# A change to a kernel

A Trainium2 kernel in raw Bass. Each change is traced through the code before it is run; then its result is given, and at the end why.

## The inputs

From the reference program:

~~~python
D_MODEL = 2048
BATCH = 1
SEQ = 512
DEPTH = 1
DEC_BATCH = 8
DEC_SEQ = 8
PAST_LEN = 4096
PAGE_SIZE = 128
D_MIX = D_MODEL
HEAD_DIM = 128
A_WIDTH = D_MIX // 2
A_HEADS = A_WIDTH // HEAD_DIM
B_WIDTH = D_MIX - A_WIDTH
B_GROUPS = B_WIDTH // HEAD_DIM
CHUNK = 128
CONV_W = 3
D_FF = ((8 * D_MODEL) // 3 + 255) // 256 * 256
IN_COLS = 2 * A_WIDTH + 3 * B_WIDTH
EPS = 1e-6
kernel_name = "hybrid_chunk_sgu_shortconv_convffn_step"
_drawn_inputs = setup_inputs
def setup_inputs(seed: int = 0) -> dict:
    key = jax.random.key(seed)
    ks = jax.random.split(key, 24)
    f32 = jnp.float32
    nrm = lambda k, s, sc=1.0: (jax.random.normal(k, s, f32) * sc)
    gain = lambda k, s: 1.0 + 0.1 * jax.random.normal(k, s, f32)
    return {
        "x_prompt": nrm(ks[0], (BATCH, SEQ, D_MODEL)),
        "x_sample": nrm(ks[1], (DEC_BATCH, DEC_SEQ, D_MODEL)),
        "state_conv_mix": nrm(ks[2], (DEPTH, DEC_BATCH, CONV_W - 1, B_WIDTH)),
        "state_conv_ffn": nrm(ks[3], (DEPTH, DEC_BATCH, CONV_W - 1, D_FF)),
        "norm_mix_g": gain(ks[4], (DEPTH, D_MODEL)),
        "w_in": nrm(ks[5], (DEPTH, D_MODEL, IN_COLS), D_MODEL ** -0.5),
        "sgu_norm_g": gain(ks[6], (DEPTH, A_WIDTH)),
        "w_s": nrm(ks[7], (DEPTH, A_HEADS, CHUNK, CHUNK), CHUNK ** -0.5),
        "b_s": gain(ks[8], (DEPTH, A_HEADS, CHUNK)),
        "conv_mix_w": nrm(ks[9], (DEPTH, CONV_W, B_WIDTH), CONV_W ** -0.5),
        "conv_mix_b": nrm(ks[10], (DEPTH, B_WIDTH), 0.01),
        "out_norm_a_g": gain(ks[11], (DEPTH, A_WIDTH)),
        "out_norm_b_g": gain(ks[12], (DEPTH, B_WIDTH)),
        "w_out": nrm(ks[13], (DEPTH, D_MIX, D_MODEL), D_MIX ** -0.5),
        "norm_ffn_g": gain(ks[14], (DEPTH, D_MODEL)),
        "w_gate": nrm(ks[15], (DEPTH, D_MODEL, D_FF), D_MODEL ** -0.5),
        "w_up": nrm(ks[16], (DEPTH, D_MODEL, D_FF), D_MODEL ** -0.5),
        "conv_ffn_w": nrm(ks[17], (DEPTH, CONV_W, D_FF), CONV_W ** -0.5),
        "conv_ffn_b": nrm(ks[18], (DEPTH, D_FF), 0.01),
        "w_down": nrm(ks[19], (DEPTH, D_FF, D_MODEL), D_FF ** -0.5),
        "final_norm_g": gain(ks[20], (D_MODEL,)),
    }
def setup_inputs(seed=0):
    import zlib
    import numpy as np
    out = dict(_drawn_inputs(seed))
    spreads = {}
    factors = {'conv_mix_b': 8.0, 'conv_ffn_b': 8.0}
    for name, (base, spread) in spreads.items():
        noise = np.random.default_rng([zlib.crc32(name.encode()), seed]).standard_normal(out[name].shape)
        drawn = base * np.exp(spread * noise) if base else spread * noise
        out[name] = __import__('jax').numpy.asarray(drawn.astype(out[name].dtype))
    for name, factor in factors.items():
        out[name] = (out[name] * factor).astype(out[name].dtype)
    return out
~~~

## The kernel

This version passes the check below. Parts that the changes do not touch are left out, as marked.

~~~python
from contextlib import ExitStack
import concourse.bass as bass
from concourse import mybir
F32 = mybir.dt.float32
F32R = mybir.dt.float32r
ALU = mybir.AluOpType
ACT = mybir.ActivationFunctionType
ds = bass.ds
P = 128
def build_layer(nc, x_prompt, x_sample, state_conv_mix, state_conv_ffn, norm_mix_g, w_in, sgu_norm_g,
                w_s, b_s, conv_mix_w, conv_mix_b, out_norm_a_g, out_norm_b_g, w_out, norm_ffn_g,
                w_gate, w_up, conv_ffn_w, conv_ffn_b, w_down, final_norm_g,
# ... lines 13 to 16 left out
    FF = w_gate.shape[2]
# ... lines 18 to 21 left out
    HALF = T // 2
# ... lines 23 to 25 left out
    FT = FF // P
    PK = KT // 2
    PJ = KT // 2
    STD = 4
    PAIRS = FT // 2
    VISITS = KT // 2
    CHUNKS = ((0, 3), (3, 3), (6, 4), (10, 4), (14, 4), (18, 4))
    LAST_V = VISITS * (len(CHUNKS) - 1)
    X2_CHUNK = 2
    JM = 4
# ... lines 36 to 39 left out
    NQ = 7
    N_LAST = N0 + NQ * (FT - STD - 1)
    D0 = N0 + NQ * (FT - STD)
# ... lines 43 to 47 left out
    with ctx:
# ... lines 49 to 56 left out
        def sb(name, shape, dt=F32, at=None):
            n = 4
            for s in shape[1:]:
                n *= s
            n = -(-n // 32) * 32
            off = place[0] if at is None else at
            if at is None:
                place[0] += n
                assert place[0] <= base + ARENA, (name, place[0] - base)
            return nc.alloc_sbuf_tensor_at(name, shape, dt, offset=off)
# ... lines 67 to 69 left out
        h_at = place[0]
# ... lines 71 to 92 left out
        FORM = 2 * PJ * HALF * 4
# ... lines 94 to 96 left out
        raw = sb("raw", [P, 2, PK, P])
# ... lines 98 to 128 left out
        rows_end = place[0] + ROWS * FT * 4
# ... lines 130 to 135 left out
        hq = sb("hq", [P, 4, 2, PJ, HALF], F32R, at=h_at)
        tq = sb("tq", [P, 2, 2, PJ, HALF], F32R, at=n_at)
        raw_c = sb("raw_c", [P, PK, P], at=h_at + 2 * FORM)
        raw_d = sb("raw_d", [P, PK, P], at=h_at + 2 * FORM + 4096)
        raw_e = sb("raw_e", [P, PK, P], at=h_at + 2 * FORM + 8192)
# ... lines 141 to 147 stand in the diff
        dw_hi = sb("dw_hi", [P, 4, JM, P], F32R, at=w_hi_at)
        dw_lo = sb("dw_lo", [P, 4, JM, P], F32R, at=w_lo_at)
        down_s = sb("down_s", [P, 2, JM, P], at=w_lo_at + 8192)
        down_s0 = sb("down_s0", [P, 3, P], at=h_at + 2 * FORM + 14336)
        assert 2 * FORM + 14336 + 3 * P * 4 <= 2 * FORM + 17280 and len(slots) * SLOT == 6 * FORM
        out_nat = sb("out_nat", [P, TB + 1, DM], at=h_at + 4 * SLOT)
# ... lines 154 to 174 left out
        raw_landed = [sem(f"raw_landed{i}") for i in range(2)]
        hi_ready = sem("hi_ready")
        lo_ready = sem("lo_ready")
        piece_done = sem("piece_done")
        down_landed = [sem(f"down_landed{i}") for i in range(2)]
        form_landed = [sem(f"form_landed{i}") for i in range(12)]
        s13_ready = sem("s13_ready")
# ... lines 182 to 186 left out
        bank_read = sem("bank_read")
        b12_read = sem("b12_read")
        c_landed = sem("c_landed")
        d_landed = sem("d_landed")
        sum_done = sem("sum_done")
# ... lines 192 to 288 left out
        act_scratch = nc.dram_tensor("act_scratch", [P, NQ * PAIRS * T], F32).ap()
        act_forms = act_scratch.rearrange("p (t j s) -> p t j s", t=NQ, j=PAIRS)
# ... lines 291 to 295 left out
        def down_sum(v):
            n = visit(v)[1]
            return down_s0[:, 0:n] if v == 0 else down_s[:, v % 2, 0:n]
        def down_form(v, k):
            n = visit(v)[1]
# ... lines 301 to 307 stand in the diff
        def act_round(r):
            return ((ue[:, 0:2, :], slice(0, 2)), (ue[:, 0:5:4, :], slice(2, 5, 2)),
                    (ue[:, 1:3, :], slice(3, 7, 3)), (ue[:, 0:1, :], slice(5, 6)))[r]
        def first_piece(i, u):
            return i * (4 * NQ) + (N0 - 4 * NQ + NQ * u)
        def banks(v):
            if v < LAST_V:
                b = 4 * (v % 2)
                return b, b + 1, b + 2, b + 3
            a, c, d = ((0, 2, 3), (2, 3, 0), (3, 0, 2))[(v - LAST_V) % 3]
# ... lines 318 to 320 left out
        def _(sp):
            def load(q, c, src, first=False):
                if not first:
                    sp.wait_ge(lo_ready, q - 1)
# ... lines 325 to 327 left out
                sp.dma_start(dst, src).then_inc(raw_landed[c % 2], 16)
# ... lines 329 to 335 left out
            sp.dma_start(vec_nat[0:KT, :], norm_mix_g[0].rearrange("(t c) -> t c", c=P)).then_inc(gain_landed, 16)
            for tb in range(TB + 1):
                if tb < TB:
                    sp.dma_start(x_nat[tb][:, :], xp[tb * P:(tb + 1) * P, :]).then_inc(xnat_landed[tb], 16)
                else:
                    sp.dma_start(x_nat[tb][0:SAMP, :], xs).then_inc(xnat_landed[tb], 16)
# ... lines 342 to 361 left out
            def quad_loads(i, u, first=False):
                n, f = first_piece(i, u), i * 4 + u
                def part(w, e, dst, landed):
                    sp.dma_start(dst, wpart(w, f, e)).then_inc(landed, 16)
                if first:
                    sp.wait_ge(lo_ready, n - 1)
                    part(w_gate, 0, raw[:, 0], raw_landed[0])
                    sp.wait_ge(b12_read, 1)
                    part(w_up, 0, raw_c[:, :, :], c_landed)
                    part(w_up, 1, raw_d[:, :, :], d_landed)
                    sp.wait_ge(lo_ready, n)
# ... lines 373 to 385 stand in the diff
                for u in range(4):
                    quad_loads(i, u)
            for v in range(VISITS * len(CHUNKS)):
# ... lines 389 to 396 stand in the diff
            for n, tb in enumerate((1, 3)):
                sp.wait_ge(out_a, n + 1)
                sp.dma_start(y_prompt[0][tb * P:(tb + 1) * P, :], out_nat[:, tb, :]).then_inc(stored_sp, 16)
            sp.wait_ge(rows_out, 5 * 16)
            sp.wait_ge(v_out[0], 16 * HEADS // 2)
            sp.wait_ge(v_out[1], 16 * HEADS // 2)
            sp.wait_ge(stored_sp, 2 * 16)
            sp.wait_ge(stored, 3 * 16)
        @block.gpsimd
        def _(pool):
# ... lines 407 to 552 left out
            def load_form(k, *free):
                f0, n = CHUNKS[k // NQ]
                pool.wait_ge(*free)
                g.dma_start(slots[k % 12][:, 0:n].bitcast(F32).rearrange("p j s t -> p (j s t)"),
                            act_forms[:, k % NQ, f0:f0 + n, :].rearrange("p j s -> p (j s)")
                            ).then_inc(form_landed[k % 12], 16)
            def add_x2(n, v):
                pool.wait_ge(bank_read, 4 * v + 4)
                g.dma_start(X[:, 2 * n:2 * n + 2, :].rearrange("p k t -> p (k t)"),
                            x2_scratch[:, 2 * n * T:(2 * n + 2) * T], accum_op=ALU.add).then_inc(x_back[n], 16)
            def sums13(v):
# ... lines 564 to 569 stand in the diff
                pool.wait_ge(ready, v + 1)
                xt = X[:, j, half * HALF:(half + 1) * HALF]
                g.tensor_tensor(xt, xt, snaps[:, n, :], ALU.add).then_inc(snap_added, 1)
            def fin_sum(j):
                pool.wait_ge(fsq_ready, j + 1)
                pool.wait_ge(facc_done, j + 1)
# ... lines 576 to 591 stand in the diff
                    g.dma_start(rows[0:5 * P, :].rearrange("(n p) c -> p n c", p=P), ffn_stage[:, 1:6, :]).then_inc(rows_out, 16)
# ... lines 593 to 599 stand in the diff
                    pool.wait_ge(x_back[gv], 16)
                if v >= VISITS:
                    pool.wait_ge(bank_read, 4 * (v - VISITS) + 4)
                    snap_add(v, 0, p1_snap, 2 * gv, 0)
                if v > LAST_V:
# ... lines 605 to 607 left out
                if v + 1 < VISITS * len(CHUNKS):
                    sums13(v + 1)
# ... lines 610 to 639 left out
        def _(act):
# ... lines 641 to 818 left out
            def act_hi(j, r, first=False):
# ... lines 820 to 832 left out
                else:
                    last = isinstance(j, int) and j == PAIRS - 1
                    act.wait_ge(act_stored, j * 48 + 16 * (r + 1 - (r == 3 and not last)))
                a.activation(st[:, :, 0, :], act_round(r)[0], ACT.Copy).then_inc(acthi_ready, 1)
            def a_landed(i, u):
                return i * 64 + (u * 16 + 16 * (G0 // 2 + 2 * STD + 1) - 64)
            def cd_landed(i, u):
                return i * 64 + (u * 16 + 16 - 64)
            def sums(i, u, k):
                return i * 16 + (u * 4 + k - 16)
            def form_hi(i, u, t):
# ... lines 844 to 857 stand in the diff
                    js = slice(4 * h, 4 * h + 4)
                    act.wait_ge(t_sub, subs - 1 + h)
                    a.activation(dst(js), x(js), ACT.Copy).then_inc(t_hi, 1)
            def std_quad(q):
# ... lines 862 to 866 left out
                else:
                    if q == STD - 1:
# ... lines 869 to 898 left out
                elif q == 2:
                    act.wait_ge(t_lo, 6)
                    t_form_hi(lambda js: xqr(js, 0, 1), lambda js: xq(js, 1, 0), 8)
            for q in range(STD):
                std_quad(q)
            def quad(i, u, prev=True, last=False):
                q = i * 4 + u
                j = i * 2 + (-1, 0, 0, 1)[u]
                n = first_piece(i, u)
                b = 4 * (u % 2)
                nxt = (i, u + 1) if u < 3 else (i + 1, 0)
# ... lines 910 to 922 stand in the diff
                a.activation(up_sum[:, HALF:T], ps[:, b + 1, 0:HALF], ACT.Copy).then_inc(s5_done, 1)
# ... lines 924 to 927 left out
                act.wait_ge(c11_done, q - (STD - 1))
                a.activation(snap[:, :], ps[:, b, 0:HALF], ACT.Copy).then_inc(s2_done, 1)
                tap2_ffn(q)
                if last:
# ... lines 932 to 959 left out
            def bank_snap(v, n, k, bank, done):
                act.wait_ge(piece_done, D0 + NQ * v + k + 1)
                if v > VISITS:
                    act.wait_ge(snap_added, 3 * (v - 1 - VISITS) + n + 1)
                elif v >= 1:
                    act.wait_ge(bank_read, 4 * (v - 1) + (1, 4, 2)[n])
                a.activation(snaps[:, n, :], ps[:, bank, 0:HALF], ACT.Copy).then_inc(done, 1)
            def last_tile(j, read):
                act.wait_ge(bank_read, read)
# ... lines 969 to 977 left out
            for v in range(VISITS * len(CHUNKS)):
                gv, m = v % VISITS, NQ * v
# ... lines 980 to 985 left out
                if v > LAST_V:
                    last_tile(2 * gv - 1, 4 * v)
# ... lines 988 to 996 stand in the diff
                    down_hi(m + 7)
                    down_hi(m + 8)
                if v >= LAST_V:
# ... lines 1000 to 1013 left out
        def _(dve):
# ... lines 1015 to 1017 left out
            def split_lo(q, c):
                dve.wait_ge(hi_ready, q + 1)
                v.tensor_tensor(w_lo[:, c % 4], raw[:, c % 2], w_hi[:, c % 4].bitcast(F32),
                                ALU.subtract).then_inc(lo_ready, 1)
# ... lines 1022 to 1032 left out
            def x_lo(u):
# ... lines 1034 to 1037 left out
                v.tensor_tensor(h_lo[at], xg_of(kq, n), h_hi[at].bitcast(F32), ALU.subtract).then_inc(xlo_ready, 1)
# ... lines 1039 to 1269 left out
            def act_lo(j, r):
                st = act_stage(j, r)[0]
                dve.wait_ge(acthi_ready, j * 4 + (r + 1))
                v.tensor_tensor(st[:, :, 1, :], act_round(r)[0], st[:, :, 0, :].bitcast(F32),
                                ALU.subtract).then_inc(act_ready, 1)
            def act_t1(j):
                dve.wait_ge(act_prod, j * 2 + 1)
                v.tensor_tensor(ue[:, 1, :], ue[:, 2, :], ue[:, 0, :], ALU.subtract).then_inc(act_sub, 1)
            def act_t32(j):
                dve.wait_ge(act_prod, j * 2 + 2)
                v.tensor_tensor(ue[:, 2, :], ue[:, 4, :], ue[:, 2, :], ALU.subtract).then_inc(act_sub, 1)
                v.tensor_tensor(ue[:, 1, :], ue[:, 4, :], ue[:, 1, :], ALU.subtract).then_inc(act_sub, 1)
            def act_t4(j):
                dve.wait_ge(act_sub, j * 4 + 3)
                dve.wait_ge(act_ready, j * 4 + 2)
                v.tensor_tensor(ue[:, 0, :], ue[:, 1, :], ue[:, 0, :], ALU.subtract).then_inc(act_sub, 1)
            def t_form(dst, in0, in1, done):
                for h in range(2):
# ... lines 1288 to 1291 left out
                    v.tensor_tensor(dst(js), in0(js), in1(js), ALU.subtract).then_inc(done, 1)
            t_count = [0]
            def form_lo(i, u, t):
                n = first_piece(i, u) + t
                c = (N0 + NQ * u + t) % 4
                dve.wait_ge(hi_ready, n + 1)
                v.tensor_tensor(w_lo[:, c], quad_form(t), w_hi[:, c].bitcast(F32), ALU.subtract).then_inc(lo_ready, 1)
            def cd_landed(i, u):
                return i * 64 + (u * 16 + 16 - 64)
            def sums(i, u, k):
                return i * 16 + (u * 4 + k - 16)
            def sum1(i, u):
                dve.wait_ge(c_landed, cd_landed(i, u))
                dve.wait_ge(d_landed, cd_landed(i, u))
# ... lines 1306 to 1318 stand in the diff
                n = G0 + 4 * q
                if q < STD - 1:
                    split2_lo(n + 4, 0)
                else:
                    form_lo(1, 0, 0)
                    sum1(1, 0)
# ... lines 1325 to 1331 stand in the diff
                    act_lo(0, 2)
                    t_form(lambda js: xqr(js, 1, 1), lambda js: xq(js, 0, 1), lambda js: xqr(js, 0, 0).bitcast(F32), t_lo)
# ... lines 1334 to 1345 left out
                    act_t32(q // 2)
                if q < STD - 1:
# ... lines 1348 to 1353 stand in the diff
                if q == 0:
                    t_form(lambda js: xq(js, 0, 0), lambda js: xq(js, 0, 1), lambda js: xq(js, 0, 0), t_sub)
                    t_form(lambda js: tq[:, 0, 1, js], lambda js: xq(js, 0, 0), lambda js: tq[:, 0, 0, js].bitcast(F32), t_lo)
                    dve.wait_ge(t_lo, 2)
                    t_form(lambda js: xq(js, 0, 0), lambda js: xq(js, 1, 1), lambda js: xq(js, 0, 0), t_sub)
                elif q == 1:
# ... lines 1360 to 1362 left out
                elif q == 2:
                    t_form(lambda js: xqr(js, 1, 0), lambda js: xq(js, 1, 0), lambda js: xqr(js, 0, 1).bitcast(F32), t_lo)
            sum4(1, 0)
            def up2(q, n, b):
                dve.wait_ge(piece_done, n)
                dve.wait_ge(s5_done, q - (STD - 1))
                v.tensor_tensor(up_sum[:, HALF:T], ps[:, b, 0:HALF], up_sum[:, HALF:T], ALU.add)
            def c21(q, b):
                dve.wait_ge(s4_done, q - (STD - 1))
                v.tensor_tensor(up_sum[:, 0:HALF], ps[:, b, 0:HALF], up_sum[:, 0:HALF], ALU.subtract).then_inc(quad_read, 1)
            def times_gate(q, j, odd):
                dve.wait_ge(act_ready, j * 4 + odd)
                to = ue[:, 4 if odd else 2, :]
                dve.wait_ge(quad_read, q - (STD - 1))
# ... lines 1377 to 1381 left out
            def quad(i, u, prev=True, last=False):
                q = i * 4 + u
                n = first_piece(i, u)
                b = 4 * (u % 2)
                nxt = (i, u + 1) if u < 3 else (i + 1, 0)
                j = i * 2 + (-1, 0, 0, 1)[u]
                if prev:
# ... lines 1389 to 1395 stand in the diff
                        act_t1(j)
                    else:
                        act_t32(j)
                form_lo(i, u, 4)
# ... lines 1400 to 1407 stand in the diff
                act_lo(j, 0 if u % 2 else 2)
                dve.wait_ge(piece_done, n + 5)
                dve.wait_ge(s2_done, q - (STD - 1))
                dve.wait_ge(rows_saved, q + HEADS)
                m = SEQ - HALF
# ... lines 1413 to 1418 stand in the diff
                    down_s2(0)
# ... lines 1420 to 1422 left out
                else:
# ... lines 1424 to 1431 stand in the diff
            def down_lo(m):
                n = visit(m // NQ)[1]
                dve.wait_ge(hi_ready, D0 + m + 1)
                v.tensor_tensor(dw_lo[:, m % 4, 0:n], down_form(m // NQ, m % NQ), dw_hi[:, m % 4, 0:n].bitcast(F32),
                                ALU.subtract).then_inc(lo_ready, 1)
            def down_s2(vi):
                dve.wait_ge(s13_ready, 2 * vi + 2)
                v.tensor_tensor(down_form(vi, 3), down_form(vi, 1), down_form(vi, 0), ALU.subtract).then_inc(s24_ready, 1)
            def down_s4(vi):
                dve.wait_ge(s24_ready, 2 * vi + 1)
                v.tensor_tensor(down_form(vi, 4), down_form(vi, 2), down_form(vi, 3), ALU.subtract).then_inc(s24_ready, 1)
# ... lines 1443 to 1454 left out
            def add_c(vi, j):
                dve.wait_ge(piece_done, D0 + NQ * vi + 3)
# ... lines 1457 to 1460 left out
                v.tensor_tensor(X[:, j, 0:HALF], snaps[:, 0, :] if vi < VISITS else X[:, j, 0:HALF], ps[:, banks(vi)[2], 0:HALF], ALU.add).then_inc(bank_read, 1)
            def add_b(vi, j):
                dve.wait_ge(piece_done, D0 + NQ * vi + 5)
# ... lines 1464 to 1467 left out
                v.tensor_tensor(X[:, j, HALF:T], snaps[:, 2, :] if vi < VISITS else X[:, j, HALF:T], ps[:, banks(vi)[1], 0:HALF], ALU.add).then_inc(bank_read, 1)
            def sub_d(vi, j):
                dve.wait_ge(piece_done, D0 + NQ * vi + 6)
                xt, d = X[:, j + 1, 0:HALF], ps[:, banks(vi)[3], 0:HALF]
                if vi < VISITS:
                    v.tensor_scalar(xt, d, -1.0, None, ALU.mult).then_inc(bank_read, 1)
                else:
                    v.tensor_tensor(xt, xt, d, ALU.subtract).then_inc(bank_read, 1)
# ... lines 1476 to 1528 left out
        def _(pe):
# ... lines 1530 to 1534 left out
            def gemm(q, c, p, q1=None, mid=None, q3=None):
                for half in range(2):
                    cols = slice(half * HALF, (half + 1) * HALF)
                    for s in range(2):
                        if half == 0:
                            pe.wait_ge(lo_ready, q + s + 1)
                        for k in range(PK):
                            kk = s * PK + k
                            last = three(pair(p, half), w_hi[:, (c + s) % 4, k, :], w_lo[:, (c + s) % 4, k, :],
# ... lines 1544 to 1549 left out
            def gemm2_by_k(q, ready, after):
                for kk in range(KT):
                    s, k = kk // PK, kk % PK
                    pe.wait_ge(ready, kk + 1)
                    for tile in range(2):
# ... lines 1555 to 1557 left out
                        for half in range(2):
                            cols = slice(half * HALF, (half + 1) * HALF)
                            last = three(pair(tile, half), w_hi[:, c, k, :], w_lo[:, c, k, :],
# ... lines 1561 to 1571 left out
            def x_transposes(tb):
                n = P if tb < TB else SAMP
                pe.wait_ge(xnat_landed[tb], 16)
                for kq in range(4):
# ... lines 1576 to 1578 left out
                    for k in range(4):
                        last = te.transpose(ps[:, 4 + kq, k * n:(k + 1) * n],
# ... lines 1581 to 1594 left out
            def params_t():
# ... lines 1596 to 1599 left out
                for r in range(4 + 2 * NB):
                    b, c = (6, r) if r < 11 else (7, r - 11)
                    last = te.transpose(ps[:, b, c * FT:(c + 1) * FT], ffn_nat[:, r, :], ident[0:FT, 0:FT])
# ... lines 1603 to 1610 left out
            for half in range(2):
                cols = slice(half * HALF, (half + 1) * HALF)
                pe.wait_ge(xlo_ready, 4 * 3 if half == 0 else 4 * (TB + 1))
                for tile in range(2):
                    if half == 0 and tile == 1:
                        pe.wait_ge(vec_ready, 3)
                    for s in range(2):
# ... lines 1618 to 1620 left out
                        for k in range(PK):
                            kk = s * PK + k
                            last = three(pair(tile, half), w_hi[:, c, k, :], w_lo[:, c, k, :],
# ... lines 1624 to 1654 left out
            def y_ssq(n):
# ... lines 1656 to 1658 left out
                for cols, out in ((slice(0, SEQ), ps[:, SSQ_BANK, :]), (slice(SEQ, T), ssq_samp)):
                    te.matmul(out, ones_r[:, :], sq_hi[:, cols], start=True, stop=False)
                    last = te.matmul(out, ones_r[:, :], sq_lo[:, cols], start=False, stop=True)
# ... lines 1662 to 1672 left out
            def step_u(i, s, q):
                pe.wait_ge(tile_read, i + (HEADS - 1))
                v_transposes(i - 1)
                def sums():
                    pe.wait_ge(v_ready, i)
                    y_ssq(i - 2)
# ... lines 1679 to 1712 left out
            def first_quad():
                for half in range(2):
                    for s in range(2):
                        for k in range(PK):
# ... lines 1717 to 1719 left out
                            for tile in range(2):
                                c = tile + 2 * s
                                if half == 0 and k == 0:
                                    pe.wait_ge(lo_ready, G0 + c + 1)
                                last = three(ps[:, 2 * tile + half, 0:HALF], w_hi[:, c, k, :], w_lo[:, c, k, :],
                                             hq[:, 2 * half + e, 0, j, :], hq[:, 2 * half + e, 1, j, :], kk == 0, kk == KT - 1)
                                if half == 1 and k == PK - 1:
                                    last.then_inc(piece_done, 1)
            def std_quad(q):
# ... lines 1729 to 1732 left out
                for tile, half in ((0, 1), (1, 1), (0, 0), (1, 0)) if q == STD - 1 else ((0, 0), (0, 1), (1, 0), (1, 1)):
                    for s in range(2):
                        c = 2 * tile + s
                        if half == halves[0]:
                            pe.wait_ge(lo_ready, G0 + 4 * q + c + 1)
                        for k in range(PK):
                            kk = s * PK + k
                            e, j = kk % 2, kk // 2
                            last = three(ps[:, b + 2 * tile + half, 0:HALF], w_hi[:, c, k, :], w_lo[:, c, k, :],
                                         hq[:, 2 * half + e, 0, j, :], hq[:, 2 * half + e, 1, j, :], kk == 0, kk == KT - 1)
                        if half == halves[1]:
                            last.then_inc(piece_done, 1)
                        elif q == STD - 1 and tile == 1 and s == 1:
                            last.then_inc(b12_read, 1)
            first_quad()
            pe.wait_ge(rms_ready, KT + 3)
# ... lines 1749 to 1758 stand in the diff
            def product(i, u, t, bank, start, stop):
                n = first_piece(i, u) + t
                c = (N0 + NQ * u + t) % 4
                pe.wait_ge(lo_ready, n + 1)
                for j in range(PJ):
                    out = ps[:, bank, 0:HALF]
                    te.matmul(out, w_hi[:, c, j, :], b_form(t, 0, j), start=start and j == 0, stop=False, skip_group_check=True)
                    te.matmul(out, w_hi[:, c, j, :], b_form(t, 1, j), start=False, stop=False, skip_group_check=True)
                    last = te.matmul(out, w_lo[:, c, j, :], b_form(t, 0, j), start=False, stop=stop and j == PJ - 1,
                                     skip_group_check=True)
                last.then_inc(piece_done, 1)
            def quad(i, u, first=False):
                q = i * 4 + u
                b = 4 * (u % 2)
                if first and u < 2:
# ... lines 1774 to 1784 stand in the diff
                product(i, u, 3, b, False, False)
                pe.wait_ge(s5_done, q - (STD - 1))
                product(i, u, 4, b + 1, False, True)
                if first and u == 0:
                    pe.wait_ge(t_lo, 8)
                product(i, u, 5, b + 3, True, True)
                pe.wait_ge(s2_done, q - (STD - 1))
                product(i, u, 6, b, False, True)
            for u in range(4):
                quad(1, u, first=True)
            with pe.Fori(2, FT // 4) as i:
                for u in range(4):
                    quad(i, u)
            def states_t():
                pe.wait_ge(rows_saved, HEADS + FT)
                pe.wait_ge(act_prod, FT)
                flat = ffn_rows[:, :, :].rearrange("p r t -> p (r t)")
                for n in range(7):
                    at, m = (0, 2 * FT) if n == 0 else (2 * FT + (n - 1) * P, min(P, 2 * NB * FT - (n - 1) * P))
                    te.transpose(ps[0:m, 4 + n // 4, (n % 4) * P:(n % 4 + 1) * P], flat[:, at:at + m], ident[:, :])
                te.transpose(ps[0:16, 6, 0:P], mix_rows[:, 0:2, :].rearrange("p r t -> p (r t)"), ident[:, :])
                te.transpose(ps[:, 6, P:2 * P], mix_rows[:, 2:, :].rearrange("p r t -> p (r t)"),
                             ident[:, :]).then_inc(rows_t, 1)
            def down_product(vi, k, bank, start, stop):
                m = NQ * vi + k
                n = visit(vi)[1]
                form = NQ * (vi // VISITS) + k
                pe.wait_ge(lo_ready, D0 + m + 1)
                if vi % VISITS == 0:
                    pe.wait_ge(form_landed[form % 12], 16 * (form // 12 + 1))
                act_f = slots[form % 12]
                out = ps[:, bank, 0:HALF]
                for j in range(n):
                    te.matmul(out, dw_hi[:, m % 4, j, :], act_f[:, j, 0, :], start=start and j == 0, stop=False, skip_group_check=True)
                    te.matmul(out, dw_hi[:, m % 4, j, :], act_f[:, j, 1, :], start=False, stop=False, skip_group_check=True)
                    last = te.matmul(out, dw_lo[:, m % 4, j, :], act_f[:, j, 0, :], start=False, stop=stop and j == n - 1,
                                     skip_group_check=True)
                last.then_inc(piece_done, 1)
            def out_t(j):
# ... lines 1824 to 1827 left out
                else:
                    pe.wait_ge(bank_read, 4 * LAST_V)
                for b in range(TB):
                    te.transpose(ps[:, 4 + 2 * s, b * P:(b + 1) * P], fin_g[s][:, b * P:(b + 1) * P], ident[:, :])
                te.transpose(ps[0:SAMP, 5 + 2 * s, 0:P], fin_g[s][:, SEQ:T], ident[:, :]).then_inc(f_t, 1)
# ... lines 1833 to 1841 stand in the diff
                down_product(vi, 0, ba, True, False)
                if vi > LAST_V:
                    pe.wait_ge(bank_read, 4 * vi - 2)
                down_product(vi, 1, bb, True, False)
                if vi > LAST_V:
                    out_t(j - 2)
                    pe.wait_ge(bank_read, 4 * vi - 1)
# ... lines 1849 to 1862 stand in the diff
            out_t(15)
            pe.wait_ge(facc_done, KT + 1)
            for tb in range(TB + 1):
                n = P if tb < TB else SAMP
                last = te.matmul(ps[0:n, 0, tb:tb + 1], facc[:, tb * P:tb * P + n], ones[:, 0:1], start=True, stop=True)
            last.then_inc(fssq_done, 1)
_INS = ["x_prompt", "x_sample", "state_conv_mix", "state_conv_ffn", "norm_mix_g", "w_in", "sgu_norm_g", "w_s",
        "b_s", "conv_mix_w", "conv_mix_b", "out_norm_a_g", "out_norm_b_g", "w_out", "norm_ffn_g", "w_gate",
        "w_up", "conv_ffn_w", "conv_ffn_b", "w_down", "final_norm_g"]
# ... lines 1872 to 1889 left out
~~~

## The check

Each version is built for the chip and then run in the instruction-level simulator with its race detector on. The run must end, and the outputs must be finite and agree with the reference within bounds. A version can fail by a data race, a semaphore race, a deadlock, NaN or inf, wrong values, a read of memory that it has not written, or a refusal by the build. The simulator fills memory that was never written with NaN and refuses most reads of bytes that still belong to an earlier tile.

## Change 1, to the kernel above

~~~diff
--- before.py
+++ after.py
@@ -141,7 +141,7 @@
         snap = sb("snap", [P, HALF], at=h_at + 2 * FORM + 17280)
         stage_b = sb("stage_b", [P, 2, 2, HALF], F32R, at=h_at + 2 * FORM + 12288)
         SLOT = JM * 2 * HALF * 4
-        slots = [sb(f"form{n}", [P, JM, 2, HALF], F32R, at=h_at + n * SLOT) for n in (0, 1, 2, 3, 9, 10, 8, 7, 6, 4, 5, 11)]
+        slots = [sb(f"form{n}", [P, JM, 2, HALF], F32R, at=h_at + n * SLOT) for n in (2, 3, 0, 1, 9, 10, 8, 7, 6, 4, 5, 11)]
         down0 = sb("down0", [P, JM, 2, 2, P], at=raw_at)
         down1 = sb("down1", [P, JM, 2, 2, P], at=w_hi_at + 8192)
         down_v0 = sb("down_v0", [P, 3, 2, 2, P], at=h_at + 2 * FORM + 8192)
@@ -301,7 +301,7 @@
             e, odd = ((0, 0), None, (1, 0), (0, 0), (1, 0), (1, 1), (0, 1))[k] or (0, 0)
             return down_sum(v) if k == 1 else down_buf(v)[:, 0:n, e, odd, :]
         def quad_form(t):
-            return (raw[:, 0], raw_e[:, :, :], raw[:, 1], raw_e[:, :, :], raw[:, 1], raw_d[:, :, :], raw_c[:, :, :])[t]
+            return (raw[:, 1], raw[:, 0], raw_e[:, :, :], raw_e[:, :, :], raw[:, 1], raw_d[:, :, :], raw[:, 0])[t]
         def act_stage(j, r):
             own = r == 2 and not (isinstance(j, int) and j in (0, PAIRS - 1))
             return (stage_b if own else stage)[:, 0:1 if r == 3 else 2], own
@@ -373,13 +373,13 @@
                     part(w_gate, 1, raw[:, 1], raw_landed[1])
                 else:
                     sp.wait_ge(sum_done, i * 16 + (u * 4 - 16))
-                    part(w_gate, 0, raw[:, 0], raw_landed[0])
+                    part(w_up, 0, raw_c[:, :, :], c_landed)
                     sp.wait_ge(lo_ready, n - 2)
                     part(w_gate, 1, raw[:, 1], raw_landed[1])
                     sp.wait_ge(lo_ready, n - 1)
                     part(w_up, 1, raw_d[:, :, :], d_landed)
                     sp.wait_ge(lo_ready, n)
-                    part(w_up, 0, raw_c[:, :, :], c_landed)
+                    part(w_gate, 0, raw[:, 0], raw_landed[0])
             for u in range(4):
                 quad_loads(1, u, first=u == 0)
             with sp.Fori(2, FT // 4) as i:
@@ -389,8 +389,8 @@
                 f0, n, g = visit(v)
                 if v == 0:
                     sp.wait_ge(stage_b_out, 16 * (PAIRS - 2))
-                    sp.wait_ge(sum_done, 4 * (FT - STD))
-                sp.wait_ge(lo_ready, N_LAST + 5 if v < 2 else D0 + NQ * (v - 1))
+                    sp.wait_ge(sum_done, 4 * (FT - STD) - 1)
+                sp.wait_ge(lo_ready, N_LAST + 4 if v == 0 else D0 if v == 1 else D0 + NQ * (v - 1))
                 sp.dma_start(down_buf(v)[:, 0:n].rearrange("p j e n c -> p (j e) (n c)"),
                              w_down[0][2 * f0 * P:2 * (f0 + n) * P, g * 2 * P:(g + 1) * 2 * P].rearrange(
                                  "(k p) c -> p k c", p=P)).then_inc(down_landed[v % 2], 16)
@@ -564,6 +564,7 @@
                 pool.wait_ge(down_landed[v % 2], 16 * (v // 2 + 1))
                 if v == 1:
                     pool.wait_ge(piece_done, D0)
+                    pool.wait_ge(s13_ready, 2)
                 g.tensor_tensor(down_sum(v), down_form(v, 6), down_form(v, 5), ALU.add).then_inc(s13_ready, 1)
                 g.tensor_tensor(down_form(v, 6), down_form(v, 0), down_form(v, 6), ALU.subtract).then_inc(s13_ready, 1)
             def snap_add(v, n, ready, j, half):
@@ -576,16 +577,15 @@
                 g.tensor_tensor(facc[:, :], facc[:, :], fin_sq[j % 2][:, :], ALU.add).then_inc(facc_done, 1)
             pool.wait_ge(act_stored, 16 * 10)
             pool.wait_ge(stage_b_out, 16 * 2)
-            for k, n in ((0, 1), (1, 1), (2, 3), (3, 3), (4, 2), (5, 4), (6, 2)):
+            for k, n in ((0, 1), (1, 1), (2, 2), (3, 2), (4, 3), (5, 4), (6, 3)):
                 if k == 2:
                     pool.wait_ge(down_landed[0], 16)
                 load_form(k, piece_done, N_LAST + n)
             store_act(PAIRS - 1, 0)
-            sums13(0)
             rows_ffn(FT - 1)
             for v in range(VISITS * len(CHUNKS)):
                 ch, gv = v // VISITS, v % VISITS
-                if v == 1:
+                if v == 3:
                     pool.wait_ge(rows_staged, 1)
                     g.dma_start(new_ffn_prompt[0, 0].rearrange("r (t c) -> (r t) c", c=P), ffn_stage[0:2 * FT, 0, :]).then_inc(rows_out, 16)
                     rows = new_ffn_sample[0].rearrange("b k (t c) -> (b k t) c", c=P)
@@ -593,7 +593,7 @@
                     g.dma_start(rows[5 * P:2 * NB * FT, :], ffn_stage[0:2 * NB * FT - 5 * P, 6, :]).then_inc(rows_out, 16)
                     g.dma_start(new_mix_prompt[0, 0].rearrange("r (t c) -> (r t) c", c=P), mix_stage[0:16, 0, :]).then_inc(rows_out, 16)
                     g.dma_start(new_mix_sample[0].rearrange("b k (t c) -> (b k t) c", c=P), mix_stage[:, 1, :]).then_inc(rows_out, 16)
-                if v == 2:
+                if v == 4:
                     pool.wait_ge(rows_out, 5 * 16)
                     g.memset(facc[:, :], 0.0).then_inc(facc_done, 1)
                 if ch == X2_CHUNK + 1:
@@ -844,14 +844,12 @@
                 n = first_piece(i, u) + t
                 c = (N0 + NQ * u + t) % 4
                 act.wait_ge(piece_done, n - 3)
-                if t == 0:
-                    act.wait_ge(raw_landed[0], a_landed(i, u))
-                elif t == 2:
-                    act.wait_ge(raw_landed[1], a_landed(i, u))
+                if t < 2:
+                    act.wait_ge(raw_landed[1 - t], a_landed(i, u))
                 elif t == 5:
                     act.wait_ge(d_landed, cd_landed(i, u))
                 else:
-                    act.wait_ge(sum_done, sums(i, u, {1: 1, 3: 2, 4: 3, 6: 4}[t]))
+                    act.wait_ge(sum_done, sums(i, u, {2: 1, 3: 2, 4: 3, 6: 4}[t]))
                 a.activation(w_hi[:, c], quad_form(t), ACT.Copy).then_inc(hi_ready, 1)
             def t_form_hi(dst, x, subs):
                 for h in range(2):
@@ -910,13 +908,13 @@
                 form_hi(i, u, 3)
                 if prev:
                     silu(q - 1)
-                act.wait_ge(piece_done, n + 1)
+                act.wait_ge(piece_done, n + 2)
                 act.wait_ge(z_ready, q + HEADS)
                 a.activation(snap[:, :], ps[:, b, 0:HALF], ACT.Copy).then_inc(s1_done, 1)
                 form_hi(i, u, 4)
                 if prev and u % 2 == 0:
                     act_hi(j, 1)
-                act.wait_ge(piece_done, n + 2)
+                act.wait_ge(piece_done, n + 3)
                 if u % 2 == 0:
                     act.wait_ge(act_ready, j * 4 + 2)
                 act.wait_ge(act_prod, q)
@@ -988,9 +986,9 @@
                 down_hi(m + 5)
                 down_hi(m + 6)
                 bank_snap(v, 2, 3, bank_a, u2_snap)
-                if v == 0:
+                if v == 2:
                     rows_stage()
-                elif v in (2, 4, 6):
+                if v in (2, 4, 6):
                     act_hi(PAIRS - 1, v // 2)
                 more = v + 1 < VISITS * len(CHUNKS)
                 if more:
@@ -1306,13 +1304,13 @@
                 dve.wait_ge(lo_ready, first_piece(i, u))
                 v.tensor_tensor(raw_e[:, :, :], raw_c[:, :, :], raw_d[:, :, :], ALU.add).then_inc(sum_done, 1)
             def sum2(i, u):
-                dve.wait_ge(lo_ready, first_piece(i, u) + 2)
+                dve.wait_ge(lo_ready, first_piece(i, u) + 3)
                 v.tensor_tensor(raw_e[:, :, :], raw_e[:, :, :], raw[:, 0], ALU.subtract).then_inc(sum_done, 1)
             def sum3(i, u):
+                dve.wait_ge(sum_done, sums(i, u, 3))
+                v.tensor_tensor(raw[:, 0], raw[:, 0], raw_c[:, :, :], ALU.subtract).then_inc(sum_done, 1)
+            def sum4(i, u):
                 dve.wait_ge(sum_done, sums(i, u, 2))
-                v.tensor_tensor(raw_c[:, :, :], raw[:, 0], raw_c[:, :, :], ALU.subtract).then_inc(sum_done, 1)
-            def sum4(i, u):
-                dve.wait_ge(lo_ready, first_piece(i, u) + 3)
                 v.tensor_tensor(raw[:, 1], raw[:, 1], raw_e[:, :, :], ALU.subtract).then_inc(sum_done, 1)
             for q in range(STD):
                 b = 4 * (q % 2)
@@ -1325,7 +1323,6 @@
                 gate_conv(q)
                 if q == STD - 1:
                     form_lo(1, 0, 1)
-                    sum2(1, 0)
                 if q == 1:
                     t_form(lambda js: tq[:, 1, 1, js], lambda js: xq(js, 0, 0), lambda js: tq[:, 1, 0, js].bitcast(F32), t_lo)
                 elif q == 2:
@@ -1348,6 +1345,7 @@
                     split2_lo(n + 6, 2)
                 else:
                     form_lo(1, 0, 2)
+                    sum2(1, 0)
                 act_lo(q // 2, q % 2)
                 if q % 2 == 1:
                     act_t4(q // 2)
@@ -1389,7 +1387,6 @@
                     up2(q - 1, n, 4 - b)
                     c21(q - 1, 4 - b)
                 form_lo(i, u, 3)
-                sum3(i, u)
                 if prev:
                     times_gate(q - 1, j, 1 - u % 2)
                     if u % 2:
@@ -1400,8 +1397,9 @@
                 if prev and u % 2 == 0:
                     act_lo(j, 1)
                     act_t4(j)
+                sum3(i, u)
                 form_lo(i, u, 5)
-                dve.wait_ge(piece_done, n + 3)
+                dve.wait_ge(piece_done, n + 2)
                 dve.wait_ge(s1_done, q - (STD - 1))
                 v.tensor_tensor(zpad[:, 2:2 + HALF], ps[:, b + 2, 0:HALF], snap[:, :], ALU.add).then_inc(c11_done, 1)
                 form_lo(i, u, 6)
@@ -1413,6 +1411,10 @@
                 v.tensor_tensor(zpad[:, 2 + HALF:2 + SEQ], ps[:, b + 1, 0:m], snap[:, 0:m], ALU.add)
                 v.tensor_tensor(zs[:, :, 2:], samp8(ps[:, b + 1, m:HALF]), samp8(snap[:, m:HALF]),
                                 ALU.add).then_inc(z_ready, 1)
+                if last:
+                    dve.wait_ge(down_landed[0], 16)
+                    v.tensor_tensor(down_sum(0), down_form(0, 6), down_form(0, 5), ALU.add).then_inc(s13_ready, 1)
+                    v.tensor_tensor(down_form(0, 6), down_form(0, 0), down_form(0, 6), ALU.subtract).then_inc(s13_ready, 1)
                 gate_conv(q)
                 if last:
                     down_lo(0)
@@ -1424,8 +1426,8 @@
                     form_lo(*nxt, 0)
                     sum1(*nxt)
                     form_lo(*nxt, 1)
+                    form_lo(*nxt, 2)
                     sum2(*nxt)
-                    form_lo(*nxt, 2)
                     sum4(*nxt)
                 if u % 2 == 0:
                     act_lo(j, 3)
@@ -1749,10 +1751,10 @@
             for q in range(1, STD):
                 std_quad(q)
             def b_form(t, part, j):
-                if t in (0, 2, 4):
-                    return hq[:, (0, 1, 3)[t // 2], part, j, :]
-                if t in (1, 3):
-                    return tq[:, t // 2, part, j, :]
+                if t in (0, 1, 4):
+                    return hq[:, {0: 1, 1: 0, 4: 3}[t], part, j, :]
+                if t in (2, 3):
+                    return tq[:, t - 2, part, j, :]
                 if t == 6:
                     return Xr[:, 2 * j + part, part * HALF:(part + 1) * HALF]
                 return Xr[:, 2 * j + part, (1 - part) * HALF:(2 - part) * HALF]
@@ -1774,11 +1776,11 @@
                     pe.wait_ge(act_prod, STD - 1 + u)
                 else:
                     pe.wait_ge(quad_read, q - (STD + 1))
-                product(i, u, 0, b, True, False)
+                product(i, u, 0, b + 2, True, True)
+                product(i, u, 1, b, True, False)
                 if first and u == 0:
                     pe.wait_ge(t_lo, 2)
-                product(i, u, 1, b + 1, True, False)
-                product(i, u, 2, b + 2, True, True)
+                product(i, u, 2, b + 1, True, False)
                 if first and u == 0:
                     pe.wait_ge(t_lo, 4)
                 pe.wait_ge(s1_done, q - (STD - 1))
@@ -1833,9 +1835,9 @@
             for vi in range(VISITS * len(CHUNKS)):
                 ba, bb, bc, bd = banks(vi)
                 j = 2 * (vi % VISITS)
-                if vi == 1:
+                if vi == 3:
                     pe.wait_ge(rows_staged, 1)
-                elif vi > LAST_V:
+                if vi > LAST_V:
                     pe.wait_ge(bank_read, 4 * vi - 3)
                 elif vi >= 2:
                     pe.wait_ge(bank_read, 4 * (vi - 1))
@@ -1849,14 +1851,15 @@
                 down_product(vi, 2, bc, True, True)
                 pe.wait_ge(p1_snap, vi + 1)
                 down_product(vi, 3, ba, False, False)
+                if vi == 2:
+                    pe.wait_ge(bank_read, 8)
+                    states_t()
                 pe.wait_ge(p5_snap, vi + 1)
                 down_product(vi, 4, bb, False, True)
                 if vi > LAST_V:
                     out_t(j - 1)
                     pe.wait_ge(bank_read, 4 * vi)
                 down_product(vi, 5, bd, True, True)
-                if vi == 0:
-                    states_t()
                 pe.wait_ge(u2_snap, vi + 1)
                 down_product(vi, 6, ba, False, True)
             out_t(14)
~~~

### Trace

1. The hunks, in the diff's order.
- `slots`: the first four positions become 2, 3, 0, 1.
- `quad_form`: t0 is `raw[:, 1]`, t1 `raw[:, 0]`, t2 and t3 `raw_e`, t4 `raw[:, 1]`, t5 `raw_d`, t6 `raw[:, 0]`.
- SP: the later `quad_loads` order is raw_c, raw[1], raw_d, raw[0]; new waits for down loads 0 and 1.
- Pool: an added `s13_ready` wait, new form-load counts, `sums13(0)` removed, row stores at v 3, `facc` memset at v 4.
- ACT: new landing and sum waits, snapshot waits at n+2 and n+3, `rows_stage` at v 2.
- DVE: sum2 and sum3 moved, and sum2, sum3 and sum4 rewritten; c11 waits for n+2; the visit-0 sums move here.
- PE: `b_form`, product order and banks; `states_t` at vi 2, and its wait at vi 3.

2. Sizes: KT 16, T 576, HALF 288, FT 44, PAIRS 22, 48 visits, LAST_V 40. A SLOT is 4·2·288·4 = 9216 bytes and FORM is 18432, two slots. Thus hq[0] is positions 0 and 1, hq[1] 2 and 3, hq[2] 4 and 5, hq[3] 6 and 7.

3. Does the algebra remain paired? Formerly A in raw[0] met hq[0] in bank b, `raw_c + raw_d` met tq[0] in b+1, and raw[1] met hq[1] in b+2. The new t1, t2 and t0 make exactly those three pairs, with starts on b, b+1 and b+2. t3 remains the sum minus A, and t4 is raw[1] minus that. t6 remains raw[0] - raw_c, now stored in raw[0]. The values agree.

4. Is each sum ordered? For i=1, u=0 the counts are sum1→1, sum2→2, sum4→3, sum3→4. sum2 waits for lo_ready N0+3, so both readers of the first raw_e value and the A forms are finished. sum4 waits for sum_done 2, covering its same-engine read-after-write on raw_e; raw[1]'s t0 readers finished before. sum3 waits for 3; raw[0]'s t1 readers and sum2 are finished. ACT's map `{2: 1, 3: 2, 4: 3, 6: 4}` matches the values read. The trip i=5, u=2 shifts each of these sum counts by 4 per quad.

5. Can a load overwrite a live raw buffer? For q=5 SP waits for sum_done 4, so sum3 has read raw_c. lo_ready n-2 covers the previous t4 and raw[1]; n-1 covers t5 and raw_d; n covers t6 and raw[0]. Forms t0 and t1 wait on `raw_landed[1 - t]`, matching raw[1] and raw[0]. The first quad loads raw[1] after lo_ready n and raw[0] after n-1, and both landing counts use the same formula. These reuses are ordered.

6. Is there a loop among SP, ACT and DVE? Next t0 needs raw[1], requested after t4. sum1 needs raw_d after t5 and raw_c after sum3. Next t1 needs raw[0] after t6. None requires a later next-quad form. The moved sum3 follows, at even u, `act_t4`, whose waits rest on earlier DVE steps and, through `act_lo(j, 1)`, on ACT's earlier `act_hi(j, 1)`, and ACT first needs it at t6. At std q=3, sum2 now follows form_lo(1,0,2), whose ACT form needs, of the sums, only sum1.

7. PSUM in a quad: piece n+1 is b+2, n+2 is b, n+3 is b+1. ACT snapshots b after n+2 and b+1 after n+3. PE holds t3 for `s1_done` and t4 for `s5_done`. DVE adds b+2 after n+2 and `s1_done`. In the first quad tq[0] still waits for t_lo 2 and tq[1] for 4. Reusing b+2 first still follows quad_read q-5, which is c21 of quad q-2. No conflict appears.

8. Early form loads: k0 and k1 use hq[1], free at +1; k2 and k3 use hq[0], free at +2. k4 and k6 use positions 9 and 8, tq[0], free at +3; k5 uses position 10, tq[1], free at +4. These assignments take tq to start at position 8, consistent with both old and new counts. In the last chunk k=35..41 uses positions 11, 2, 3, 0, 1, 9, 10. out_nat starts at position 4 and spans 40960 bytes, ending inside position 8, so it avoids all of them.

9. Down load 0 covers raw_e and part of stage_b. Total sums are 160; the 159th is the last sum4, and the 160th touches raw[0] and raw_c only. lo_ready N_LAST+4 covers the last raw_e form, and stage_b_out 320 is retained. Load 1 must have moved its wait to D0 because raw[0] is live until t6; D0 = N_LAST+7 covers it. The body of `down_buf` is left out, but down0 at `raw_at` fits that wait.

10. DVE waits for down_landed[0] before the last gate_conv. Could that be circular? All seven last forms are already low-split, and act_lo(20,2) belongs to u=2. act_hi(21,0), which precedes this point, requires earlier stage stores through pair 20. Pool's store order is left out; the printed lines show no dependency of the (20,2) store on this gate_conv. ACT's `s2_done` comes before its last branch, so its down forms cannot withhold it.

11. The new DVE sums read landed down_v0 and write down_s0, inside retired stage_b. The second overwrites form 6 after the first reads it. The Trainium skill's VectorE page calls its queue strict FIFO and warns of same-engine read-after-write; this pair is write-after-read, on which that page is silent, so it is likely but not surely fine; down_s2 waits for both increments. Both operands start at partition 0 in SBUF. Pool's visit-1 increments wait for s13_ready 2, so the counts 1 and 2 can only be DVE's.

12. Could SP's second down_landed[0] increment satisfy Pool's k=2 wait? Load 2 needs lo_ready D0+7, hence weight slots recycled through visit-0 product 2. That product needs form 2, loaded after Pool passed the wait. It cannot confuse the count.

13. `states_t` now writes banks 4 to 6 at vi 2, whose products use 0 to 3. bank_read 8 proves visits 0 and 1 read out, and vi 3 waits for rows_staged before bank 4. ACT's rows_stage follows its u2 snapshot, whose product precedes states_t, so no loop is seen. Pool reaches v 3 after issuing visit-3 sums; facc's memset still follows rows_out 80. Aliases of ffn_stage and ffn_rows are left out.

14. Visit 1 lost rows_staged, which implied act_prod 44. Does bank 4 race with quad 43? Visit 1 product 0 needs lo_ready D0+8, from DVE's down_lo(7). The last c21, itself behind ACT's `s4_done`, would have to precede that in DVE's queue. Its exact place is left out; visit 0 has the same kind of order for bank 0. No printed line opens a race.

15. The buffer renaming, counts and bank changes agree. The riskiest new access is visit 1 writing banks 4 to 7, closed through lo_ready D0+8 if the final quad reads precede it. Hidden row aliases are a smaller doubt. The forecast is a pass.

Verdict before the run: it passes the check (chance of passing: 80 in 100).

### Result

The version passed the check.

## Why change 1 passed

A near version failed with a data race:

~~~text
RaceCondition: Single-core race (core 0)
WRITE(form0_104) without proper synchronization with prior op READ(hq_97) which is PE instruction #12990, but this WRITE is only synchronized with PE instructions through #12987. The current op is SDMA packets on SWDGE queue 0 (qPoolDynamic) engines 0,1,2,3,4,5,6,7,8,9,10,11,12,13,14,15 (#129 on engine 0).
Prior Instruction I-13522 :  PE Matmult out=[dt.float32@ps_set+2048:[[4096, 128], [1, 288]]] in=[dt.float32r@hq_97_set:[[18432, 128], [1, 288]], dt.float32r@w_lo_71_set+2048:[[4096, 128], [1, 128]]] start_tensor_calc=False stop_tensor_calc=False tile_size=(128, 128) tile_position=(0, 0) 
[cut]
~~~

From that version to this one (the hunks that bear on the fault; 8 others are left out):

~~~diff
--- before.py
+++ after.py
@@ -142,5 +142,5 @@
         stage_b = sb("stage_b", [P, 2, 2, HALF], F32R, at=h_at + 2 * FORM + 12288)
         SLOT = JM * 2 * HALF * 4
-        slots = [sb(f"form{n}", [P, JM, 2, HALF], F32R, at=h_at + n * SLOT) for n in (0, 1, 2, 3, 9, 10, 8, 7, 6, 4, 5, 11)]
+        slots = [sb(f"form{n}", [P, JM, 2, HALF], F32R, at=h_at + n * SLOT) for n in (2, 3, 0, 1, 9, 10, 8, 7, 6, 4, 5, 11)]
         down0 = sb("down0", [P, JM, 2, 2, P], at=raw_at)
         down1 = sb("down1", [P, JM, 2, 2, P], at=w_hi_at + 8192)
@@ -577,14 +578,13 @@
             pool.wait_ge(act_stored, 16 * 10)
             pool.wait_ge(stage_b_out, 16 * 2)
-            for k, n in ((0, 1), (1, 1), (2, 3), (3, 3), (4, 2), (5, 4), (6, 2)):
+            for k, n in ((0, 1), (1, 1), (2, 2), (3, 2), (4, 3), (5, 4), (6, 3)):
                 if k == 2:
                     pool.wait_ge(down_landed[0], 16)
                 load_form(k, piece_done, N_LAST + n)
             store_act(PAIRS - 1, 0)
-            sums13(0)
             rows_ffn(FT - 1)
             for v in range(VISITS * len(CHUNKS)):
                 ch, gv = v // VISITS, v % VISITS
-                if v == 1:
+                if v == 3:
                     pool.wait_ge(rows_staged, 1)
                     g.dma_start(new_ffn_prompt[0, 0].rearrange("r (t c) -> (r t) c", c=P), ffn_stage[0:2 * FT, 0, :]).then_inc(rows_out, 16)
~~~

The easiest break is a form load landing on an activation operand that PE still reads. The swap makes product 0 of the last quad read `hq[1]` and product 1 read `hq[0]`. The passing version lists positions `(2, 3, 0, 1, ...)`. Forms 0 and 1 fill `hq[1]` after `piece_done` N_LAST+1, and forms 2 and 3 fill `hq[0]` after N_LAST+2. Forms 4 and 6 over `tq[0]` wait for +3, and form 5 over `tq[1]` for +4.

The near version kept `(0, 1, 2, 3, ...)` and `(0, 1), (1, 1)`; that it already had the swapped products is read from the message, since its product lines are not printed. Its `form0` therefore overwrote `hq[0]` after product 0 alone. The message names this pair: a write to `form0_104`, a PE read at the start of `hq_97`, and output offset 2048, which is bank 4. That is bank `b` at u = 3, where product 1 writes. PE was synchronized only through #12987, while the read is #12990.

The near version's `(4, 2)` and `(6, 2)` name counts below product 2's read of `tq[0]`, but Pool has by then passed the waits of `(2, 3)` and `(3, 3)`, which cover it. In the original kernel product 0 read `hq[0]`, so +1 protected form 0. The rule, from code and message: the wait, or one that Pool passed before it, must cover the last product reading the overwritten bytes.

On a chip. No chip run of this version is shown, and a pass in the simulator leaves that open.

The trace in hindsight. The forecast was right. Step 8 decided it: its slot positions and counts match the reordered products, with N_LAST+1, +2, +3 and +4 for `hq[1]`, `hq[0]`, `tq[0]` and `tq[1]`. One attribution is false. Step 11 says "The Trainium skill's VectorE page calls its queue strict FIFO"; the TensorE and PSUM pages say that, while the VectorE page supplies the read-after-write warning. Step 8 inferred the start of `tq` because `n_at` is left out. Steps 9, 10, 13 and 14 rested partly on left-out lines: `down_buf`, Pool's store order, the row aliases and the place of the last c21. The pass settles those doubts in the simulator only.

To carry over. When products are reordered and their operand buffers are reused by later loads, recount for each load which product last reads the bytes at its slot, and compare that with the load's wait.
